# A change to a kernel

A Trainium2 kernel in raw Bass. Each change is traced through the code before it is run; then its result is given, and at the end why.

## The inputs

From the reference program:

~~~python
D_MODEL = 2048
BATCH = 1
SEQ = 256
DEPTH = 1
CHUNK = 64
N_MEM = 256
RMS_EPS = 1e-6
RW_HEADS = 16
RW_HEAD_DIM = 64
RW_WIDTH = RW_HEADS * RW_HEAD_DIM
RW_DECAY_LORA = 64
RW_AAA_LORA = 64
RW_GATE_LORA = 160
RW_GN_EPS = 64e-5
RW_COLS = 3 * RW_WIDTH + RW_DECAY_LORA + RW_AAA_LORA + RW_GATE_LORA
GDN_QK_HEADS = 4
GDN_V_HEADS = 8
GDN_HEAD_DIM = 128
GDN_QK_WIDTH = GDN_QK_HEADS * GDN_HEAD_DIM
GDN_V_WIDTH = GDN_V_HEADS * GDN_HEAD_DIM
GDN_CONV = 4
GDN_CONV_CH = 2 * GDN_QK_WIDTH + GDN_V_WIDTH
GDN_COLS = GDN_CONV_CH + GDN_V_WIDTH + 2 * GDN_V_HEADS
N_BRANCH = 2
BRANCH_WIDTH = 1024
GATE_COLS = N_BRANCH * D_MODEL
IN_COLS = RW_COLS + GDN_COLS + GATE_COLS
MEM_HEADS = 4
MEM_HEAD_DIM = D_MODEL // MEM_HEADS
D_FF = 5632
kernel_name = "rwkv7_gdn_macaron_hybrid"
~~~

The reference program's inputs, by name, type and shape:

~~~text
x: float32 [1, 256, 2048]
mem: float32 [1, 256, 2048]
ffn1_norm: float32 [1, 2048]
ffn1_w_gate: float32 [1, 2048, 5632]
ffn1_w_up: float32 [1, 2048, 5632]
ffn1_w_down: float32 [1, 5632, 2048]
mix_norm: float32 [1, 2048]
w_in: float32 [1, 2048, 10544]
rw_shift_mu: float32 [1, 3360]
rw_w0: float32 [1, 1024]
rw_w2: float32 [1, 64, 1024]
rw_a0: float32 [1, 1024]
rw_a2: float32 [1, 64, 1024]
rw_g2: float32 [1, 160, 1024]
rw_k_k: float32 [1, 1024]
rw_k_a: float32 [1, 1024]
rw_r_k: float32 [1, 16, 64]
rw_ln_w: float32 [1, 1024]
rw_ln_b: float32 [1, 1024]
gdn_conv_w: float32 [1, 4, 2048]
gdn_a_log: float32 [1, 8]
gdn_dt_bias: float32 [1, 8]
gdn_norm_w: float32 [1, 128]
w_lift: float32 [1, 2, 1024, 2048]
w_out: float32 [1, 2048, 2048]
mem_q_norm: float32 [1, 2048]
mem_kv_norm: float32 [1, 2048]
w_mq: float32 [1, 2048, 2048]
w_mk: float32 [1, 2048, 2048]
w_mv: float32 [1, 2048, 2048]
w_mo: float32 [1, 2048, 2048]
ffn2_norm: float32 [1, 2048]
ffn2_w_gate: float32 [1, 2048, 5632]
ffn2_w_up: float32 [1, 2048, 5632]
ffn2_w_down: float32 [1, 5632, 2048]
final_norm: float32 [2048]
~~~

## The kernel

This version passes the check below. Parts that the changes do not touch are left out, as marked.

~~~python
from contextlib import ExitStack
import concourse.bass as bass
from concourse import mybir
F32 = mybir.dt.float32
F32R = mybir.dt.float32r
ALU = mybir.AluOpType
ACT = mybir.ActivationFunctionType
AX_X = mybir.AxisListType.X
ds = bass.ds
P = 128
T = 256
TT = T // P
D = 2048
KT = D // P
F = 5632
FT = F // P
CW = 512
SK = 2
RING = 4
NFC = F // CW
NDC = D // CW
RMS_EPS = 1e-6
C = 64
NCH = T // C
# ... lines 25 to 28 left out
LORA = LORA_D + LORA_A + LORA_G
RW_COLS = 3 * RW + LORA
GH = 128
GHV = 8
# ... lines 33 to 39 left out
AUXW = LORA + 2 * GHV
MH = 4
MHD = D // MH
MHK = MHD // P
HALVES = 2
# ... lines 45 to 54 left out
    else:
        PRM[_entry[0]] = _at
        _at += _entry[1]
# ... lines 58 to 95 stand in the diff
    last = [None, None]
    def products(phase, n, nk, ups=None):
        out = []
        for c in range(n):
            k = nk[c % len(nk)]
            par = state["p"] % 2
            if ups is not None and c % 2 == 1:
                released = ("nat_ready", ups + c // 2 + 1)
            else:
                state["freed"][par] += 1
                released = (("pair_free0", "pair_free1")[par], state["freed"][par])
# ... lines 107 to 111 left out
        prods[phase] = out
    def turned(phase, n, split=True):
        turns[phase] = (state["t"], state["s"])
# ... lines 115 to 125 left out
    for hf in range(HALVES):
        products(f"gdn{hf}", 3, [KT])
    for hf in range(HALVES):
# ... lines 129 to 142 left out
def build(nc, A, stop=None):
    prods, turns = plan()
    with ExitStack() as ctx:
        sems = {}
        def sem(name):
            if name not in sems:
                sems[name] = ctx.enter_context(nc.semaphore(name))
            return sems[name]
        base = -(-nc.sbuf_base // 64) * 64
# ... lines 152 to 158 left out
        xhi = at("xhi", 64, [KT, T], F32R)
        xlo = at("xlo", 80, [KT, T], F32R)
        ident = at("ident", 96, [P])
# ... lines 162 to 172 left out
        hhi = at("hhi", AR, [FT, T], F32R)
        hlo = at("hlo", AR + 44, [FT, T], F32R)
        nat = at("nat", 193, [TT, CW])
        gs = at("gs", 197, [TT, CW])
        xf = at("xf", 201, [4, T])
        ss = at("ss", 205, [TT, NDC])
        ssum = at("ssum", 205.0625, [TT])
        rms = at("rms", 205.125, [TT])
        rstd = at("rstd", 205.1875, [TT])
# ... lines 182 to 184 left out
        pa = ctx.enter_context(nc.psum_tensor("pa", [P, 4, T], F32))
        pb = ctx.enter_context(nc.psum_tensor("pb", [P, 4, T], F32))
        def pair(par):
            return pp[:, 2 * par:2 * par + 2, :]
        LOADED = [sem(f"loaded{s}") for s in range(RING)]
        whi_ready, wlo_ready, slot_used = sem("whi_ready"), sem("wlo_ready"), sem("slot_used")
        nat_ready, turned, xf_ready = sem("nat_ready"), sem("turned"), sem("xf_ready")
# ... lines 192 to 197 stand in the diff
        def slot_of(base_slot, j, i=0):
            n = base_slot + j
            twice = sum(min(max((n - first) // RING + 1, 0), 2) for first in two_pieces)
            return n % RING, n + 16 * i, 16 * (n // RING + 1 + twice) + 64 * i
        def wait_pair(eng, need):
            if need is not None:
                eng.wait_ge(sem(need[0]), need[1])
        def load_slot(sp, src, base_slot, j, i=0, width=CW):
# ... lines 206 to 209 left out
            sp.dma_start(dst, src).then_inc(LOADED[s], 16)
        def split_hi(act, base_slot, j, i=0, width=CW):
            s, n, ld = slot_of(base_slot, j, i)
            act.wait_ge(LOADED[s], ld)
            if not (isinstance(n, int) and n < RING):
                act.wait_ge(slot_used, n - RING + 1)
            nc.scalar.activation(whi[:, s, :, 0:width], raw[:, s, :, 0:width], ACT.Copy).then_inc(whi_ready, 1)
        def split_lo(dve, base_slot, j, i=0, width=CW):
            s, n, _ = slot_of(base_slot, j, i)
# ... lines 219 to 228 stand in the diff
            pe.wait_ge(wlo_ready, n + 1)
            for kk in range(SK):
                k = j * SK + kk
                first, final = k == 0, k == pr["ns"] * SK - 1
                for tt in range(TT):
                    tok = slice(tt * P, (tt + 1) * P)
                    out = pp[:, 2 * pr["par"] + tt, 0:width]
                    w_hi, w_lo = whi[:, s, kk, 0:width], wlo[:, s, kk, 0:width]
                    nc.tensor.matmul(out, a_hi[:, k0 + k, tok], w_hi, start=first, stop=False)
                    nc.tensor.matmul(out, a_lo[:, k0 + k, tok], w_hi, start=False, stop=False)
                    mm = nc.tensor.matmul(out, a_hi[:, k0 + k, tok], w_lo, start=False, stop=final)
            mm.then_inc(slot_used, 1)
        BG = [pr for phase in ("gdn1", "rw0", "rw1", "gates") for pr in prods[phase]]
# ... lines 242 to 250 left out
        def bg_pe(pe, name):
            for n in range(at_pe[0], upto[name]):
                pr, j = BG[n // (KT // SK)], n % (KT // SK)
# ... lines 254 to 264 left out
        def spool_out(act, q, spool):
            pr = BG[q]
# ... lines 267 to 269 left out
            nc.scalar.activation(spool[:, :, :], pair(pr["par"]), ACT.Copy).then_inc(sem(pr["released"][0]), 1)
            act.wait_ge(sem(pr["released"][0]), pr["released"][1])
# ... lines 272 to 276 left out
        def turn(pe, t, src_ready=None):
            if src_ready is None:
                pe.wait_ge(nat_ready, t + 1)
            else:
                pe.wait_ge(*src_ready)
            if not (isinstance(t, int) and t == 0):
                pe.wait_ge(xf_ready, t)
            for kk in range(4):
                for tt in range(TT):
                    mm = nc.tensor.transpose(pa[:, kk, tt * P:(tt + 1) * P], nat[:, tt, kk * P:(kk + 1) * P], ident[:, :])
            mm.then_inc(turned, 1)
        def take(dve, t, s, gain=None):
            dve.wait_ge(turned, t + 1)
            if not (isinstance(s, int) and s == 0):
                dve.wait_ge(hi_ready, s)
                dve.wait_ge(x_ready, s)
            if gain is None:
                nc.vector.tensor_copy(xf[:, :, :], pa[:, :, :]).then_inc(xf_ready, 1)
            else:
                for kk in range(4):
                    op = nc.vector.tensor_scalar(xf[:, kk, :], pa[:, kk, :], prm[:, gain + kk:gain + kk + 1], None, ALU.mult)
                op.then_inc(xf_ready, 1)
        def x_hi(act, t, dst):
            act.wait_ge(xf_ready, t + 1)
            nc.scalar.activation(dst, xf[:, :, :], ACT.Copy).then_inc(hi_ready, 1)
        def x_lo(dve, s, dst_hi, dst_lo):
            dve.wait_ge(hi_ready, s + 1)
            nc.vector.tensor_tensor(dst_lo, xf[:, :, :], dst_hi.bitcast(F32), ALU.subtract).then_inc(x_ready, 1)
# ... lines 305 to 311 left out
        def norm_root(act, q):
            act.wait_ge(ms_ready, q + 1)
            nc.scalar.activation(rms[:, :], ssum[:, :], ACT.Sqrt, bias=epsn[:, 0:1], scale=1.0 / D).then_inc(rms_ready, 1)
        def norm_scale(dve, q):
# ... lines 316 to 343 stand in the diff
            chain[name] = chain.get(name, 0) + 1
            ins.then_inc(sem(name), 1)
            eng.wait_ge(sem(name), chain[name])
        dve_engine, act_engine, pool_engine = type(nc.vector), type(nc.scalar), type(nc.gpsimd)
        def ffn_load(sp, tag, w_gate, w_up, w_down):
            gu, dn = prods[tag + "gu"], prods[tag + "dn"]
            def chunk(i):
                for m, w in enumerate((w_gate, w_up)):
                    for j in range(KT // SK):
                        src = w[j * SK * P:(j + 1) * SK * P, ds(i * CW, CW)].rearrange("(k p) n -> p k n", p=P)
                        load_slot(sp, src, gu[m]["slot"], j, i)
# ... lines 355 to 357 left out
            for c in range(NDC):
                for j in range(FT // SK):
                    src = w_down[j * SK * P:(j + 1) * SK * P, c * CW:(c + 1) * CW].rearrange("(k p) n -> p k n", p=P)
                    load_slot(sp, src, dn[c]["slot"], j)
# ... lines 362 to 382 stand in the diff
            def chunk(i, first):
                for j in range(RING if first else 0, KT // SK):
                    split_hi(act, gu[0]["slot"], j, i)
                for j in range(KT // SK):
                    split_hi(act, gu[1]["slot"], j, i)
                    if j == 4:
                        if not first:
                            x_hi(act, t0 + i - 1, hhi[:, ds(4 * i - 4, 4), :])
                        act.wait_ge(slot_used, gu[0]["done"] + 16 * i)
                        act.wait_ge(nat_ready, t0 + i)
                        nc.scalar.activation(gs[:, :, :], pair(gu[0]["par"]), ACT.Silu).then_inc(sem(gu[0]["released"][0]), 1)
# ... lines 394 to 405 stand in the diff
        def ffn_dve(dve, tag):
            gu, dn = prods[tag + "gu"], prods[tag + "dn"]
            t0, s0 = turns[tag + "act"]
            def gated(i):
                dve.wait_ge(slot_used, gu[1]["done"] + 16 * i)
                dve.wait_ge(sem(gu[0]["released"][0]), gu[0]["released"][1] + i)
                dve.wait_ge(turned, t0 + i)
                nc.vector.tensor_tensor(nat[:, :, :], gs[:, :, :], pair(gu[1]["par"]), ALU.mult).then_inc(nat_ready, 1)
            def chunk(i, first):
                for j in range(RING if first else 0, KT // SK):
                    split_lo(dve, gu[0]["slot"], j, i)
                    if j == 4 and not first:
                        gated(i - 1)
                for j in range(KT // SK):
                    split_lo(dve, gu[1]["slot"], j, i)
                    if j == 2 and not first:
                        take(dve, t0 + i - 1, s0 + i - 1)
                    if j == 6 and not first:
                        x_lo(dve, s0 + i - 1, hhi[:, ds(4 * i - 4, 4), :], hlo[:, ds(4 * i - 4, 4), :])
# ... lines 425 to 438 stand in the diff
            dve.wait_ge(slot_used, pr["done"])
            hc = h[:, :, c * CW:(c + 1) * CW]
            nc.vector.scalar_tensor_tensor(hc, pair(pr["par"]), scale, hc, ALU.mult, ALU.add).then_inc(sem(pr["released"][0]), 1)
        auxt = at("auxt", AR, [3, T + 1])
        lora = at("lora", AR + 3.25, [3, T])
# ... lines 444 to 491 left out
        bonus = at("bonus", AR + 22.75, [4, T])
# ... lines 493 to 497 left out
        mhi = at("mhi", AR + 48, [KT, T], F32R)
        mlo = at("mlo", AR + 64, [KT, T], F32R)
# ... lines 500 to 506 left out
        pt_m = at("pt_m", AR + 84, [2, TT, T])
# ... lines 508 to 525 left out
        bank = [pa[:, 0:2, :], pa[:, 2:4, :], pb[:, 0:2, :], pb[:, 2:4, :]]
# ... lines 527 to 544 left out
            def mark(k):
                bg_pe(pe, f"inv{v}.{k}")
# ... lines 547 to 592 left out
        def invert_dve(dve, v, buf, out):
            a, b, c, d, e, f = buf
            def step(n, ins_of):
                dve.wait_ge(sem("inv_mm"), INV_MM * v + n)
                ins_of().then_inc(sem("inv_dve"), 1)
# ... lines 598 to 616 left out
        def mix_nat(dve, pr, m):
            dve.wait_ge(slot_used, pr["done"])
            if m > 0:
                dve.wait_ge(sem("mix_turned"), m)
            nc.vector.tensor_copy(nat[:, :, :], pair(pr["par"])).then_inc(sem(pr["released"][0]), 1)
# ... lines 622 to 629 left out
        def mix_take(dve, dst, m):
            dve.wait_ge(sem("mix_turned"), m + 1)
            nc.vector.tensor_copy(dst, pa[:, :, :]).then_inc(sem("mix_take"), 1)
# ... lines 633 to 639 stand in the diff
                nc.tensor.transpose(pa[:, 0, tok], nat[:, tt, 0:P], ident[:, :])
                nc.tensor.transpose(pa[:, 1, tok], nat[:, tt, P:2 * P], ident[:, :])
# ... lines 642 to 646 left out
            for tt in range(TT):
                tok = slice(tt * P, (tt + 1) * P)
                nc.tensor.transpose(pb[:, 2, 8 * tt:8 * tt + 8], gc_t[0:GHV, tok], ident[0:GHV, 0:GHV])
                mm = nc.tensor.transpose(pb[:, 2, 16 + 8 * tt:24 + 8 * tt], beta_t[0:GHV, tok], ident[0:GHV, 0:GHV])
# ... lines 651 to 656 stand in the diff
            v_.tensor_copy(nat[:, :, 0:AUXW], pair(AUX["par"])[:, :, 0:AUXW]).then_inc(sem(AUX["released"][0]), 1)
            link(dve, v_.memset(auxt[:, :, :], 0.0))
# ... lines 659 to 699 left out
                mix_turn(pe, 0, nat, (sem(g[0]["released"][0]), g[0]["released"][1]))
                multiply(pe, g[2], g[2]["free"], (xhi, xlo))
                mix_turn(pe, 1, nat, (sem(g[1]["released"][0]), g[1]["released"][1]))
# ... lines 703 to 787 left out
                nc.scalar.activation(zg[:, :, :], pair(g[2]["par"]), ACT.Silu).then_inc(sem(g[2]["released"][0]), 1)
# ... lines 789 to 850 left out
                        w = prm[:, PRM["conv"] + 16 * tap + tile:PRM["conv"] + 16 * tap + tile + 1]
# ... lines 852 to 933 left out
                dve.wait_ge(sem(g[2]["released"][0]), g[2]["released"][1])
# ... lines 935 to 1103 left out
        def rw_dve(dve, hf):
# ... lines 1105 to 1174 left out
            for k, (dst, lo, hi) in enumerate(((bn, 2, 4), (kn_r, 0, 2), (vn_r, 2, 4))):
                dve.wait_ge(sem("r_nat_turned"), 3 * hf + k + 1)
                src = (pa, pb)[lo // 2][:, :, :].rearrange("p a t -> p (a t)")
# ... lines 1178 to 1210 left out
            v_.tensor_tensor(yv, yv, mroot2[:, :].unsqueeze(2).to_broadcast([P, 16, RH]), ALU.subtract).then_inc(sem("r_cent"), 1)
# ... lines 1212 to 1222 left out
            v_.tensor_tensor(xf[:, :, :], xf[:, :, :], gt[:, :, :], ALU.mult).then_inc(sem("y_ready"), 1)
            dve.wait_ge(sem("y_ready"), HALVES + n)
# ... lines 1225 to 1227 left out
        def lift_pe(pe):
            L = prods["lift"]
            t0, s0 = turns["merged"]
            pe.wait_ge(sem("y_split"), 1)
            for c in range(NDC):
                multiply(pe, L[2 * c], L[2 * c]["free"], (yhi, ylo))
# ... lines 1234 to 1241 stand in the diff
            act.wait_ge(sem("gb_loaded"), 16 * (c + 1))
            nc.scalar.activation(gb[:, :, :], gb[:, :, :], ACT.Sigmoid).then_inc(sem("gates_ready"), 1)
        def lift_act(act):
            L = prods["lift"]
            t0, s0 = turns["merged"]
            act.wait_ge(sem("y_loaded"), 16)
            copy(act, yhi[:, :, :], yf[:, :, :]).then_inc(sem("y_hi"), 1)
            for c in range(NDC):
# ... lines 1250 to 1253 left out
                    gates_act(act, 0)
                for j in range(lb["ns"]):
                    split_hi(act, lb["slot"], j)
# ... lines 1257 to 1263 stand in the diff
            L = prods["lift"]
            t0, s0 = turns["merged"]
            v_ = nc.vector
            def branch(c, m, gate):
                pr = L[2 * c + m]
                dve.wait_ge(slot_used, pr["done"])
                dve.wait_ge(sem("gates_ready"), c + 1)
                v_.tensor_tensor(gate[:, :, :], gate[:, :, :], pair(pr["par"]), ALU.mult).then_inc(sem(pr["released"][0]), 1)
                dve.wait_ge(sem(pr["released"][0]), pr["released"][1])
            def merge(c):
                if c > 0:
                    dve.wait_ge(turned, t0 + c)
                else:
                    dve.wait_ge(sem("r_out_turned"), HALVES)
                v_.tensor_tensor(nat[:, :, :], ga[:, :, :], gb[:, :, :], ALU.add).then_inc(nat_ready, 1)
            dve.wait_ge(sem("y_hi"), 1)
            v_.tensor_tensor(ylo[:, :, :], yf[:, :, :], yhi[:, :, :].bitcast(F32), ALU.subtract).then_inc(sem("y_split"), 1)
            for c in range(NDC):
# ... lines 1282 to 1292 left out
                if c > 0:
                    x_lo(dve, s0 + c - 1, mhi[:, 4 * c - 4:4 * c, :], mlo[:, 4 * c - 4:4 * c, :])
            for j in range(RING):
# ... lines 1296 to 1320 stand in the diff
            pe.wait_ge(xf_ready, th + NDC)
            pe.wait_ge(sem(Q[NDC - 1]["released"][0]), Q[NDC - 1]["released"][1])
            for g in range(MH + 1):
                if g < MH:
# ... lines 1325 to 1327 left out
                    for tt in range(TT):
                        for kk in range(MHK):
                            mm = nc.tensor.matmul(sc[:, tt, :], qt[:, MHK * g + kk, tt * P:(tt + 1) * P], kt_m[:, MHK * g + kk, :],
                                                  start=(kk == 0), stop=(kk == MHK - 1))
# ... lines 1332 to 1338 stand in the diff
                                                     ident[:, :])
                    mm.then_inc(sem("p_turned"), 1)
                    pe.wait_ge(sem("p_t"), e + 1)
                    if e >= 2:
                        pe.wait_ge(sem("o_take"), e - 1)
                    out = pair(e % 2).rearrange("p a (b t) -> p (a b) t", t=T)
                    for kk in range(MHK):
                        for mt in range(TT):
# ... lines 1347 to 1364 stand in the diff
                        sumsq(act, h, 3, c - 1)
                        x_hi(act, tm + c - 1, xhi[:, 4 * c - 4:4 * c, :])
            for j in range(RING):
                split_hi(act, KV[0]["slot"], j)
            act.wait_ge(sem(O[3]["released"][0]), O[3]["released"][1])
# ... lines 1370 to 1387 left out
            for g in range(MH + 1):
                if g < MH:
                    act.wait_ge(sem("p_max"), g + 1)
                    for tt in range(TT):
                        op = nc.scalar.activation(pr_m[:, g % 2, tt, :], bank[2 + g % 2][:, tt, :], ACT.Exp, bias=nmx[:, g, tt:tt + 1],
                                                  scale=MHD ** -0.5, accum_out=den[:, g, tt:tt + 1])
                    op.then_inc(sem("p_exp"), 1)
                if g > 0:
                    act.wait_ge(sem("o_take"), g)
                    e = g - 1
                    copy(act, xhi[:, MHK * e:MHK * (e + 1), :], xf[:, :, :]).then_inc(sem("o_hi"), 1)
            for c in range(NDC):
                for j in range(RING if c == 0 else 0, KT // SK):
                    split_hi(act, MO[c]["slot"], j)
                    if c > 0 and j == 5:
                        act.wait_ge(sem(MO[c - 1]["released"][0]), MO[c - 1]["released"][1])
                        sumsq(act, h, 4, c - 1)
        def attn_dve(dve):
# ... lines 1406 to 1415 stand in the diff
                        take(dve, tm + c - 1, sm + c - 1, PRM["mem_kv_norm"] + 4 * (c - 1))
                        norm_chunk(dve, msb, c, tm + c)
                    if c > 0 and j == 7:
# ... lines 1419 to 1424 left out
            def k_nat(c):
                dve.wait_ge(slot_used, KV[c]["done"])
                dve.wait_ge(turned, tk + c)
                v_.tensor_copy(nat[:, :, :], pair(KV[c]["par"])).then_inc(nat_ready, 1)
                dve.wait_ge(nat_ready, tk + c + 1)
                dve.sem_inc(sem(KV[c]["released"][0]), 1)
            def plain(dst, t):
                dve.wait_ge(turned, t + 1)
                v_.tensor_copy(dst, pa[:, :, :]).then_inc(xf_ready, 1)
            def v_nat(c):
                dve.wait_ge(slot_used, KV[NDC + c]["done"])
                v_.tensor_copy(v_m[:, :, c * CW:(c + 1) * CW], pair(KV[NDC + c]["par"])).then_inc(sem(KV[NDC + c]["released"][0]), 1)
# ... lines 1437 to 1462 left out
            def q_nat(c):
                dve.wait_ge(slot_used, Q[c]["done"])
                dve.wait_ge(turned, th + c)
                v_.tensor_copy(nat[:, :, :], pair(Q[c]["par"])).then_inc(nat_ready, 1)
                dve.wait_ge(nat_ready, th + c + 1)
                dve.sem_inc(sem(Q[c]["released"][0]), 1)
# ... lines 1469 to 1475 left out
            for j in range(RING):
                split_lo(dve, MO[0]["slot"], j)
            plain(qt[:, 8:12, :], th + 2)
            q_nat(3)
            plain(qt[:, 12:16, :], th + 3)
            for g in range(MH + 1):
                if g < MH:
                    dve.wait_ge(sem("p_scores"), g + 1)
                    link(dve, v_.tensor_reduce(mx[:, g, :], bank[2 + g % 2], AX_X, ALU.max))
                    v_.tensor_scalar(nmx[:, g, :], mx[:, g, :], -MHD ** -0.5, None, ALU.mult).then_inc(sem("p_max"), 1)
                    dve.wait_ge(sem("p_exp"), g + 1)
                    link(dve, v_.reciprocal(rden[:, g, :], den[:, g, :]))
                    for tt in range(TT):
                        op = v_.tensor_scalar(pr_m[:, g % 2, tt, :], pr_m[:, g % 2, tt, :], rden[:, g, tt:tt + 1], None, ALU.mult)
                    op.then_inc(sem("p_norm"), 1)
                    dve.wait_ge(sem("p_turned"), g + 1)
                    v_.tensor_copy(pt_m[:, g % 2, :, :], bank[g % 2]).then_inc(sem("p_t"), 1)
                if g > 0:
                    e = g - 1
                    dve.wait_ge(sem("o_mm"), e + 1)
                    if e > 0:
                        dve.wait_ge(sem("o_hi"), e)
                        dve.wait_ge(sem("o_ready"), e)
                    v_.tensor_copy(xf[:, :, :], pair(e % 2).rearrange("p a (b t) -> p (a b) t", t=T)).then_inc(sem("o_take"), 1)
                    dve.wait_ge(sem("o_hi"), e + 1)
                    v_.tensor_tensor(xlo[:, MHK * e:MHK * (e + 1), :], xf[:, :, :], xhi[:, MHK * e:MHK * (e + 1), :].bitcast(F32),
                                     ALU.subtract).then_inc(sem("o_ready"), 1)
            for c in range(NDC):
                for j in range(RING if c == 0 else 0, KT // SK):
                    split_lo(dve, MO[c]["slot"], j)
                    if c > 0 and j == 4:
                        residual(dve, MO[c - 1], c - 1, 1.0)
# ... lines 1508 to 1514 left out
        def store_y(sp, tile, n):
            sp.wait_ge(sem("y_ready"), n)
            sp.dma_start(y_turned[tile:tile + 4].rearrange("k p t -> p k t"), xf[:, :, :]).then_inc(sem("y_stored"), 16)
        def last_sumsq(act, pr, q):
            act.wait_ge(sem(pr["released"][0]), pr["released"][1])
# ... lines 1520 to 1522 left out
        def _(pool):
            g = nc.gpsimd
            g.memset(nat[:, :, :], 0.0).then_inc(prm_clear, 1)
# ... lines 1526 to 1533 stand in the diff
            for c in range(2):
                rows = slice(c * C, (c + 1) * C)
                link(pool, g.memset(headones[rows, rows], 1.0))
                link(pool, g.affine_select(out=eye[rows, :], in_=eye[rows, :], compare_op=ALU.not_equal, fill=1.0, base=0,
                                           pattern=[[-1, C]], channel_multiplier=1))
                for mask, op, pattern in ((m_inc, ALU.is_ge, [[1, C]]), (m_up, ALU.is_gt, [[1, C]]),
                                          (m_upo, ALU.is_gt, [[16, C // 16], [0, 16]])):
                    link(pool, g.affine_select(out=mask[rows, :], in_=ones[rows, 0:C], compare_op=op, fill=0.0, base=0,
                                               pattern=pattern, channel_multiplier=-1))
# ... lines 1543 to 1546 left out
            g.affine_select(out=sel[0:GHV, :, :], in_=sel[0:GHV, :, :], compare_op=ALU.is_equal, fill=0.0, base=0,
                            pattern=[[-1, GHV], [0, P]], channel_multiplier=1).then_inc(consts_ready, 1)
# ... lines 1549 to 1570 left out
            for c in range(NDC):
                free = () if c == 0 else (("nat_ready", turns["merged"][0] + c),)
                if c == 0:
                    free = (("r_std", 2),)
# ... lines 1575 to 1583 left out
        def _(sp):
# ... lines 1585 to 1593 left out
            def weights(w, cols, pr, rows0=0):
                for j in range(pr["ns"]):
                    rows = slice(rows0 + j * SK * P, rows0 + (j + 1) * SK * P)
                    load_slot(sp, w[rows, cols].rearrange("(k p) n -> p k n", p=P), pr["slot"], j)
            w_in = A["w_in"][0]
            for j in range(KT // SK):
                rows = slice(j * SK * P, (j + 1) * SK * P)
# ... lines 1601 to 1604 left out
            for hf in range(HALVES):
                g = prods[f"gdn{hf}"]
                for j in range(KT // SK):
                    rows = slice(j * SK * P, (j + 1) * SK * P)
# ... lines 1609 to 1622 left out
            sp.wait_ge(slot_used, prods["lift"][-1]["done"])
# ... lines 1624 to 1636 left out
        def _(act):
            next_hi(act, "f1gu")
# ... lines 1639 to 1651 stand in the diff
            aux_act(act)
            for hf in range(HALVES):
# ... lines 1654 to 1656 left out
            next_hi(act, "lift")
            lift_act(act)
# ... lines 1659 to 1665 stand in the diff
        @block.vector
        def _(dve):
            dve.wait_ge(prm_turned, 1)
# ... lines 1669 to 1680 stand in the diff
            aux_dve(dve)
            for hf in range(HALVES):
# ... lines 1683 to 1685 left out
            next_lo(dve, "lift")
            lift_dve(dve)
# ... lines 1688 to 1694 stand in the diff
            dve.wait_ge(sem("fgain_loaded"), 16)
            for c in range(NDC):
                cols = slice(c * CW, (c + 1) * CW)
                for tt in range(TT):
                    op = nc.vector.scalar_tensor_tensor(h[:, tt, cols], h[:, tt, cols], rstd[:, tt:tt + 1], fgain[:, cols], ALU.mult, ALU.mult)
# ... lines 1700 to 1714 stand in the diff
            for hf in range(HALVES):
# ... lines 1716 to 1722 stand in the diff
        return v.rearrange("(m p) -> m p", p=P)
    mu = A["rw_shift_mu"][0]
# ... lines 1725 to 1754 left out
~~~

## The check

Each version is built for the chip and then run in the instruction-level simulator with its race detector on. The run must end, and the outputs must be finite and agree with the reference within bounds. A version can fail by a data race, a semaphore race, a deadlock, NaN or inf, wrong values, a read of memory that it has not written, or a refusal by the build. The simulator fills memory that was never written with NaN and refuses most reads of bytes that still belong to an earlier tile.

## Change 1, to the kernel above

~~~diff
--- before.py
+++ after.py
@@ -58,38 +58,48 @@
 NPRM = _at
 def background():
     marks = []
-    def mark(name, n):
-        marks.append((name, n))
-    def inversion(v, weights):
-        for k in range(10):
-            mark(f"inv{v}.{k + 1}", weights[k])
+    def section(key, names):
+        assert len(names) == len(SLOTS_BEHIND[key])
+        marks.extend(zip(names, SLOTS_BEHIND[key]))
+    def inversion(v):
+        section(f"inv{v}", [f"inv{v}.{k + 1}" for k in range(10)])
     for hf in range(HALVES):
-        for name, n in zip(("conv", "norms", "rows", "naturals", "mats"), W_GDN[hf]):
-            mark(f"gdn{hf}.{name}", n)
-        inversion(hf, W_INV[hf])
-        for c in range(NCH):
-            for name, n in zip(("ks", "vnew", "state"), W_GCH[hf]):
-                mark(f"gdn{hf}.{name}{c}", n)
-        mark(f"gdn{hf}.out", W_GOUT[hf])
+        section(f"gdn{hf}", [f"gdn{hf}.{name}" for name in ("conv", "norms", "rows", "naturals", "mats")])
+        inversion(hf)
+        section(f"gdn{hf}.chunks", [f"gdn{hf}.{name}{c}" for c in range(NCH) for name in ("ks", "vnew", "state")])
+        section(f"gdn{hf}.out", [f"gdn{hf}.out"])
     for hf in range(HALVES):
-        for name, n in zip(("lora", "g", "r", "k", "v", "shift", "kk", "tilde", "bonus", "nat"), W_RW[hf]):
-            mark(f"rw{hf}.{name}", n)
+        section(f"rw{hf}", [f"rw{hf}.{name}" for name in ("lora", "g", "r", "k", "v", "shift", "kk", "tilde", "bonus", "nat")])
         for tt in range(TT):
-            mark(f"rw{hf}.mats{tt}", W_RMATS[hf])
-            inversion(HALVES + TT * hf + tt, W_INV[HALVES + TT * hf + tt])
-        for c in range(NCH):
-            for name, n in zip(("r", "sa", "y"), W_RCH[hf]):
-                mark(f"rw{hf}.{name}{c}", n)
-        mark(f"rw{hf}.out", W_ROUT[hf])
+            section(f"rw{hf}.mats{tt}", [f"rw{hf}.mats{tt}"])
+            inversion(HALVES + TT * hf + tt)
+        section(f"rw{hf}.chunks", [f"rw{hf}.{name}{c}" for c in range(NCH) for name in ("r", "sa", "y")])
+        section(f"rw{hf}.out", [f"rw{hf}.out"])
     return marks
-W_GDN = [[8, 2, 2, 2, 2], [8, 2, 2, 2, 2]]
-W_INV = [[1] * 9 + [0]] * 2 + [[1] * 4 + [0] * 6] * 4
-W_GCH = [[1, 0, 1], [1, 0, 1]]
-W_GOUT = [2, 2]
-W_RW = [[1, 1, 1, 1, 1, 2, 2, 3, 2, 1], [1, 1, 1, 1, 1, 2, 2, 3, 2, 1]]
-W_RMATS = [1, 1]
-W_RCH = [[0, 1, 0], [0, 0, 0]]
-W_ROUT = [1, 0]
+SLOTS_BEHIND = {
+    "gdn0": [8, 2, 2, 2, 2],
+    "inv0": [1, 1, 1, 1, 1, 1, 1, 1, 1, 0],
+    "gdn0.chunks": [1, 0, 1, 1, 0, 1, 1, 0, 1, 1, 0, 1],
+    "gdn0.out": [2],
+    "gdn1": [8, 2, 2, 2, 2],
+    "inv1": [1, 1, 1, 1, 1, 1, 1, 1, 1, 0],
+    "gdn1.chunks": [1, 0, 1, 1, 0, 1, 1, 0, 1, 1, 0, 1],
+    "gdn1.out": [2],
+    "rw0": [1, 1, 1, 1, 1, 2, 2, 3, 2, 1],
+    "rw0.mats0": [1],
+    "inv2": [1, 1, 1, 1, 0, 0, 0, 0, 0, 0],
+    "rw0.mats1": [1],
+    "inv3": [1, 1, 1, 1, 0, 0, 0, 0, 0, 0],
+    "rw0.chunks": [0, 1, 0, 0, 1, 0, 0, 1, 0, 0, 1, 0],
+    "rw0.out": [1],
+    "rw1": [1, 1, 1, 1, 1, 2, 2, 3, 2, 1],
+    "rw1.mats0": [1],
+    "inv4": [1, 1, 1, 1, 0, 0, 0, 0, 0, 0],
+    "rw1.mats1": [1],
+    "inv5": [1, 1, 1, 1, 0, 0, 0, 0, 0, 0],
+    "rw1.chunks": [0, 0, 0, 0, 0, 0, 0, 0, 0, 0, 0, 0],
+    "rw1.out": [0],
+}
 def plan():
     prods, turns = {}, {}
     state = dict(p=0, slot=0, t=0, s=0, freed=[0, 0])
@@ -192,6 +202,7 @@
         hi_ready, x_ready = sem("hi_ready"), sem("x_ready")
         sumsq_ready, ms_ready, rms_ready = sem("sumsq_ready"), sem("ms_ready"), sem("rms_ready")
         x_loaded, prm_clear, prm_loaded = sem("x_loaded"), sem("prm_clear"), sem("prm_loaded")
+        rstd_ready, ident_ready = sem("rstd_ready"), sem("ident_ready")
         consts_ready, prm_turned, prm_ready, eps_ready = sem("consts_ready"), sem("prm_turned"), sem("prm_ready"), sem("eps_ready")
         stored = sem("stored")
         two_pieces = [prods[k][0]["slot"] for k in ("aux", "gdn0", "gdn1")]
@@ -219,10 +230,23 @@
             dve.wait_ge(whi_ready, n + 1)
             nc.vector.tensor_tensor(wlo[:, s, :, 0:width], raw[:, s, :, 0:width],
                                     whi[:, s, :, 0:width].bitcast(F32), ALU.subtract).then_inc(wlo_ready, 1)
-        def multiply(pe, pr, free, acts, i=0, width=CW, k0=0):
+        def multiply(pe, pr, free, acts, i=0, width=CW, k0=0, ahead_of=()):
             wait_pair(pe, free)
             for j in range(pr["ns"]):
+                for slot, step in ahead_of:
+                    if slot == j:
+                        step()
                 multiply_slot(pe, pr, j, acts, i, width, k0)
+        def multiply_normed(pe, pr, free, tag, width=CW):
+            t, s = turns[tag]
+            turn(pe, t)
+            wait_pair(pe, free)
+            for c in range(NDC):
+                if c + 1 < NDC:
+                    turn(pe, t + c + 1)
+                pe.wait_ge(x_ready, s + c + 1)
+                for j in range(2 * c, 2 * c + 2):
+                    multiply_slot(pe, pr, j, (xhi, xlo), width=width)
         def multiply_slot(pe, pr, j, acts, i=0, width=CW, k0=0):
             a_hi, a_lo = acts
             s, n, _ = slot_of(pr["slot"], j, i)
@@ -316,28 +340,33 @@
             dve.wait_ge(sumsq_ready, NDC * (q + 1))
             nc.vector.tensor_reduce(ssum[:, :], ss[:, :, :], AX_X, ALU.add).then_inc(ms_ready, 1)
             dve.wait_ge(rms_ready, q + 1)
-            link(dve, nc.vector.reciprocal(rstd[:, :], rms[:, :]))
+            nc.vector.reciprocal(rstd[:, :], rms[:, :]).then_inc(rstd_ready, 1)
+            dve.wait_ge(rstd_ready, q + 1)
         def norm_chunk(dve, src, c, t):
             if t > 0:
                 dve.wait_ge(turned, t)
             for tt in range(TT):
                 op = nc.vector.tensor_scalar(nat[:, tt, :], src[:, tt, c * CW:(c + 1) * CW], rstd[:, tt:tt + 1], None, ALU.mult)
             op.then_inc(nat_ready, 1)
-        def norm_dve(dve, q, src, tag, gain):
+        def norm_dve(dve, q, tag, gain):
             t, s = turns[tag]
             norm_scale(dve, q)
             for c in range(NDC):
-                norm_chunk(dve, src, c, t + c)
                 take(dve, t + c, s + c, PRM[gain] + 4 * c)
                 x_lo(dve, s + c, xhi[:, 4 * c:4 * c + 4, :], xlo[:, 4 * c:4 * c + 4, :])
-        def norm_act(act, q, tag):
+        def norm_act(act, q, src, tag):
             t, s = turns[tag]
             norm_root(act, q)
-            for c in range(NDC):
-                x_hi(act, t + c, xhi[:, 4 * c:4 * c + 4, :])
-        def norm_pe(pe, tag):
-            for c in range(NDC):
-                turn(pe, turns[tag][0] + c)
+            act.wait_ge(rstd_ready, q + 1)
+            for c in range(NDC + 1):
+                if c < NDC:
+                    if t + c > 0:
+                        act.wait_ge(turned, t + c)
+                    for tt in range(TT):
+                        op = nc.scalar.activation(nat[:, tt, :], src[:, tt, c * CW:(c + 1) * CW], ACT.Copy, scale=rstd[:, tt:tt + 1])
+                    op.then_inc(nat_ready, 1)
+                if c > 0:
+                    x_hi(act, t + c - 1, xhi[:, 4 * c - 4:4 * c, :])
         chain = {}
         def link(eng, ins):
             name = {dve_engine: "dve_chain", act_engine: "act_chain", pool_engine: "pool_chain"}[type(eng)]
@@ -362,21 +391,17 @@
         def ffn_pe(pe, tag):
             gu, dn = prods[tag + "gu"], prods[tag + "dn"]
             t0, s0 = turns[tag + "act"]
-            def chunk(i, first):
-                gate_free = gu[0]["free"] if first else (gu[0]["released"][0], gu[0]["released"][1] + i - 1)
-                up_free = gu[1]["free"] if first else ("nat_ready", t0 + i)
-                multiply(pe, gu[0], gate_free, (xhi, xlo), i)
-                if not first:
-                    turn(pe, t0 + i - 1)
-                multiply(pe, gu[1], up_free, (xhi, xlo), i)
-            pe.wait_ge(x_ready, turns[tag + "norm"][1] + NDC)
-            chunk(0, True)
+            multiply_normed(pe, gu[0], gu[0]["free"], tag + "norm")
+            multiply(pe, gu[1], gu[1]["free"], (xhi, xlo))
             with pe.Fori(1, NFC) as i:
-                chunk(i, False)
-            turn(pe, t0 + NFC - 1)
-            pe.wait_ge(x_ready, s0 + NFC)
-            for c in range(NDC):
-                multiply(pe, dn[c], dn[c]["free"], (hhi, hlo))
+                multiply(pe, gu[0], (gu[0]["released"][0], gu[0]["released"][1] + i - 1), (xhi, xlo), i)
+                turn(pe, t0 + i - 1)
+                multiply(pe, gu[1], ("nat_ready", t0 + i), (xhi, xlo), i)
+            pe.wait_ge(x_ready, s0 + NFC - 1)
+            for c in range(NDC):
+                late = ((RING, lambda: turn(pe, t0 + NFC - 1)),
+                        (FT // SK - 2, lambda: pe.wait_ge(x_ready, s0 + NFC))) if c == 0 else ()
+                multiply(pe, dn[c], dn[c]["free"], (hhi, hlo), ahead_of=late)
         def ffn_act(act, tag):
             gu, dn = prods[tag + "gu"], prods[tag + "dn"]
             t0, s0 = turns[tag + "act"]
@@ -394,12 +419,11 @@
             chunk(0, True)
             with act.Fori(1, NFC) as i:
                 chunk(i, False)
-            for j in range(RING):
-                split_hi(act, dn[0]["slot"], j)
-            x_hi(act, t0 + NFC - 1, hhi[:, 4 * NFC - 4:4 * NFC, :])
-            for c in range(NDC):
-                for j in range(RING if c == 0 else 0, FT // SK):
+            for c in range(NDC):
+                for j in range(FT // SK):
                     split_hi(act, dn[c]["slot"], j)
+                    if c == 0 and j == 7:
+                        x_hi(act, t0 + NFC - 1, hhi[:, 4 * NFC - 4:4 * NFC, :])
                     if c > 0 and j == 5:
                         act.wait_ge(sem(dn[c - 1]["released"][0]), dn[c - 1]["released"][1])
                         sumsq(act, h, 1 if tag == "f1" else 5, c - 1)
@@ -425,14 +449,15 @@
             chunk(0, True)
             with dve.Fori(1, NFC) as i:
                 chunk(i, False)
-            for j in range(RING):
-                split_lo(dve, dn[0]["slot"], j)
-            gated(NFC - 1)
-            take(dve, t0 + NFC - 1, s0 + NFC - 1)
-            x_lo(dve, s0 + NFC - 1, hhi[:, 4 * NFC - 4:4 * NFC, :], hlo[:, 4 * NFC - 4:4 * NFC, :])
-            for c in range(NDC):
-                for j in range(RING if c == 0 else 0, FT // SK):
+            for c in range(NDC):
+                for j in range(FT // SK):
                     split_lo(dve, dn[c]["slot"], j)
+                    if c == 0 and j == 3:
+                        gated(NFC - 1)
+                    if c == 0 and j == 6:
+                        take(dve, t0 + NFC - 1, s0 + NFC - 1)
+                    if c == 0 and j == 9:
+                        x_lo(dve, s0 + NFC - 1, hhi[:, 4 * NFC - 4:4 * NFC, :], hlo[:, 4 * NFC - 4:4 * NFC, :])
                     if c > 0 and j == 4:
                         residual(dve, dn[c - 1], c - 1, 0.5)
         def residual(dve, pr, c, scale):
@@ -633,7 +658,8 @@
             dve.wait_ge(sem("mix_take"), m + 1)
         AUX = prods["aux"][0]
         def aux_pe(pe):
-            multiply(pe, AUX, AUX["free"], (xhi, xlo), width=AUXW)
+            pe.wait_ge(consts_ready, 1)
+            multiply_normed(pe, AUX, AUX["free"], "mixnorm", width=AUXW)
             pe.wait_ge(sem(AUX["released"][0]), AUX["released"][1])
             for tt in range(TT):
                 tok = slice(tt * P, (tt + 1) * P)
@@ -651,6 +677,7 @@
             mm.then_inc(sem("scalars_turned"), 1)
         def aux_dve(dve):
             v_ = nc.vector
+            dve.wait_ge(consts_ready, 1)
             for cell, value in ((eps_q, RMS_EPS * GH), (eps_k, RMS_EPS), (eps_gn, RW_GN_EPS), (one_c, 1.0)):
                 link(dve, v_.memset(cell, value))
             dve.wait_ge(slot_used, AUX["done"])
@@ -1234,8 +1261,7 @@
                 if c > 0:
                     turn(pe, t0 + c - 1)
                 multiply(pe, L[2 * c + 1], L[2 * c + 1]["free"], (yhi, ylo), k0=8)
-            turn(pe, t0 + NDC - 1)
-            pe.wait_ge(x_ready, s0 + NDC)
+            pe.wait_ge(x_ready, s0 + 2)
         def gates_act(act, c):
             act.wait_ge(sem("ga_loaded"), 16 * (c + 1))
             nc.scalar.activation(ga[:, :, :], ga[:, :, :], ACT.Sigmoid)
@@ -1257,7 +1283,7 @@
                 if c > 0:
                     x_hi(act, t0 + c - 1, mhi[:, 4 * c - 4:4 * c, :])
                     gates_act(act, c)
-            for j in range(RING):
+            for j in range(6):
                 split_hi(act, prods["out"][0]["slot"], j)
             x_hi(act, t0 + NDC - 1, mhi[:, 12:16, :])
         def lift_dve(dve):
@@ -1296,25 +1322,30 @@
                 split_lo(dve, prods["out"][0]["slot"], j)
             branch(NDC - 1, 1, gb)
             merge(NDC - 1)
+            for j in (4, 5):
+                split_lo(dve, prods["out"][0]["slot"], j)
             take(dve, t0 + NDC - 1, s0 + NDC - 1)
             x_lo(dve, s0 + NDC - 1, mhi[:, 12:16, :], mlo[:, 12:16, :])
         def attn_pe(pe):
             O, KV, Q, MO = prods["out"], prods["mkv"], prods["mq"], prods["mo"]
             tm, tk, tq, th = (turns[k][0] for k in ("memnorm", "mk", "qnorm", "mq"))
-            for c in range(NDC):
-                multiply(pe, O[c], O[c]["free"], (mhi, mlo))
+            tg, sg = turns["merged"]
+            def chunks(s, *which):
+                return tuple((2 * c, lambda c=c: pe.wait_ge(x_ready, s + c + 1)) for c in which)
+            for c in range(NDC):
+                late = ((RING, lambda: turn(pe, tg + NDC - 1)),) + chunks(sg, 2, 3) if c == 0 else ()
+                multiply(pe, O[c], O[c]["free"], (mhi, mlo), ahead_of=late)
                 turn(pe, tm + c)
-            pe.wait_ge(x_ready, turns["memnorm"][1] + NDC)
             for c in range(2 * NDC):
-                multiply(pe, KV[c], KV[c]["free"], (xhi, xlo))
+                late = chunks(turns["memnorm"][1], 0, 1, 2, 3) if c == 0 else ()
+                multiply(pe, KV[c], KV[c]["free"], (xhi, xlo), ahead_of=late)
                 if 1 <= c <= NDC:
                     turn(pe, tk + c - 1)
                 if c > NDC:
                     turn(pe, tq + c - NDC - 1)
-            turn(pe, tq + NDC - 1)
-            pe.wait_ge(x_ready, turns["qnorm"][1] + NDC)
-            for c in range(NDC):
-                multiply(pe, Q[c], Q[c]["free"], (mhi, mlo))
+            for c in range(NDC):
+                late = ((RING, lambda: turn(pe, tq + NDC - 1)),) + chunks(turns["qnorm"][1], 0, 1, 2, 3) if c == 0 else ()
+                multiply(pe, Q[c], Q[c]["free"], (mhi, mlo), ahead_of=late)
                 if c > 0:
                     turn(pe, th + c - 1)
             turn(pe, th + NDC - 1)
@@ -1332,7 +1363,14 @@
                     mm.then_inc(sem("p_scores"), 1)
                 if g > 0:
                     e = g - 1
-                    pe.wait_ge(sem("p_norm"), e + 1)
+                    if e < MH - 1:
+                        pe.wait_ge(sem("p_norm"), e + 1)
+                    if e == MH - 1:
+                        pe.wait_ge(sem("o_take"), MH - 1)
+                        pe.wait_ge(sem("o_ready"), MH - 2)
+                        for j in range(RING):
+                            multiply_slot(pe, MO[0], j, (xhi, xlo))
+                        pe.wait_ge(sem("p_norm"), e + 1)
                     for mt in range(TT):
                         for tt in range(TT):
                             mm = nc.tensor.transpose(bank[e % 2][:, mt, tt * P:(tt + 1) * P], pr_m[:, e % 2, tt, mt * P:(mt + 1) * P],
@@ -1347,18 +1385,23 @@
                             mm = nc.tensor.matmul(out[:, kk, :], v_m[:, mt, e * MHD + kk * P:e * MHD + (kk + 1) * P],
                                                   pt_m[:, e % 2, mt, :], start=(mt == 0), stop=(mt == TT - 1))
                     mm.then_inc(sem("o_mm"), 1)
-            pe.wait_ge(sem("o_ready"), MH)
-            for c in range(NDC):
+            for j in range(RING, KT // SK):
+                if j % 2 == 0:
+                    pe.wait_ge(sem("o_ready"), j // 2 + 1)
+                multiply_slot(pe, MO[0], j, (xhi, xlo))
+            for c in range(1, NDC):
                 multiply(pe, MO[c], MO[c]["free"], (xhi, xlo))
         def attn_act(act):
             O, KV, Q, MO = prods["out"], prods["mkv"], prods["mq"], prods["mo"]
             tm, tk, tq, th = (turns[k][0] for k in ("memnorm", "mk", "qnorm", "mq"))
+            split_hi(act, O[0]["slot"], 6)
+            split_hi(act, O[0]["slot"], 7)
             act.wait_ge(sem("mem_loaded"), 16 * TT)
             for c in range(NDC):
                 sumsq(act, msb, 2, c)
             norm_root(act, 2)
             for c in range(NDC):
-                for j in range(RING if c == 0 else 0, KT // SK):
+                for j in range(KT // SK if c == 0 else 0, KT // SK):
                     split_hi(act, O[c]["slot"], j)
                     if c > 0 and j == 5:
                         act.wait_ge(sem(O[c - 1]["released"][0]), O[c - 1]["released"][1])
@@ -1406,10 +1449,12 @@
             O, KV, Q, MO = prods["out"], prods["mkv"], prods["mq"], prods["mo"]
             (tm, sm), (tk, _), (tq, sq), (th, _) = (turns[k] for k in ("memnorm", "mk", "qnorm", "mq"))
             v_ = nc.vector
+            split_lo(dve, O[0]["slot"], 6)
+            split_lo(dve, O[0]["slot"], 7)
             norm_scale(dve, 2)
             norm_chunk(dve, msb, 0, tm)
             for c in range(NDC):
-                for j in range(RING if c == 0 else 0, KT // SK):
+                for j in range(KT // SK if c == 0 else 0, KT // SK):
                     split_lo(dve, O[c]["slot"], j)
                     if c > 0 and j == 4:
                         residual(dve, O[c - 1], c - 1, 1.0)
@@ -1526,8 +1571,9 @@
             pool.wait_ge(prm_clear, 1)
             link(pool, g.memset(epsn[:, :], RMS_EPS))
             link(pool, g.memset(ident[:, :], 0.0))
-            link(pool, g.affine_select(out=ident[:, :], in_=ident[:, :], compare_op=ALU.not_equal, fill=1.0, base=0,
-                                       pattern=[[-1, P]], channel_multiplier=1))
+            g.affine_select(out=ident[:, :], in_=ident[:, :], compare_op=ALU.not_equal, fill=1.0, base=0,
+                            pattern=[[-1, P]], channel_multiplier=1).then_inc(ident_ready, 1)
+            pool.wait_ge(ident_ready, 1)
             link(pool, g.memset(ones[:, :], 1.0))
             link(pool, g.memset(headones[:, :], 0.0))
             link(pool, g.memset(eye[:, :], 0.0))
@@ -1639,13 +1685,14 @@
             act.wait_ge(x_loaded, 16 * TT)
             for c in range(NDC):
                 sumsq(act, h, 0, c)
-            act.wait_ge(consts_ready, 1)
-            norm_act(act, 0, "f1norm")
+            act.wait_ge(ident_ready, 1)
+            act.wait_ge(prm_turned, 1)
+            norm_act(act, 0, h, "f1norm")
             ffn_act(act, "f1")
             for j in range(RING):
                 split_hi(act, AUX["slot"], j, width=AUXW)
             last_sumsq(act, prods["f1dn"][3], 1)
-            norm_act(act, 1, "mixnorm")
+            norm_act(act, 1, h, "mixnorm")
             for j in range(RING, KT // SK):
                 split_hi(act, AUX["slot"], j, width=AUXW)
             next_hi(act, "gdn0")
@@ -1659,7 +1706,7 @@
             attn_act(act)
             next_hi(act, "f2gu")
             last_sumsq(act, prods["mo"][3], 4)
-            norm_act(act, 4, "f2norm")
+            norm_act(act, 4, h, "f2norm")
             ffn_act(act, "f2")
             last_sumsq(act, prods["f2dn"][3], 5)
             norm_root(act, 5)
@@ -1669,12 +1716,12 @@
             nc.vector.tensor_copy(prm[:, 0:NPRM], pb[:, :, :].rearrange("p a b -> p (a b)")[:, 0:NPRM]).then_inc(prm_ready, 1)
             dve.wait_ge(prm_ready, 1)
             next_lo(dve, "f1gu")
-            norm_dve(dve, 0, h, "f1norm", "ffn1_norm")
+            norm_dve(dve, 0, "f1norm", "ffn1_norm")
             ffn_dve(dve, "f1")
             for j in range(RING):
                 split_lo(dve, AUX["slot"], j, width=AUXW)
             residual(dve, prods["f1dn"][3], 3, 0.5)
-            norm_dve(dve, 1, h, "mixnorm", "mix_norm")
+            norm_dve(dve, 1, "mixnorm", "mix_norm")
             for j in range(RING, KT // SK):
                 split_lo(dve, AUX["slot"], j, width=AUXW)
             next_lo(dve, "gdn0")
@@ -1688,7 +1735,7 @@
             attn_dve(dve)
             next_lo(dve, "f2gu")
             residual(dve, prods["mo"][3], 3, 1.0)
-            norm_dve(dve, 4, h, "f2norm", "ffn2_norm")
+            norm_dve(dve, 4, "f2norm", "ffn2_norm")
             ffn_dve(dve, "f2")
             residual(dve, prods["f2dn"][3], 3, 0.5)
             norm_scale(dve, 5)
@@ -1700,15 +1747,12 @@
                 op.then_inc(sem("out_ready"), 1)
         @block.tensor
         def _(pe):
-            pe.wait_ge(consts_ready, 1)
+            pe.wait_ge(ident_ready, 1)
             pe.wait_ge(prm_loaded, 16 * len(PRM))
             for g in range(2):
                 mm = nc.tensor.transpose(pb[:, g // 2, g * P:(g + 1) * P], nat[:, g, 0:P], ident[:, :])
             mm.then_inc(prm_turned, 1)
-            norm_pe(pe, "f1norm")
             ffn_pe(pe, "f1")
-            norm_pe(pe, "mixnorm")
-            pe.wait_ge(x_ready, turns["mixnorm"][1] + NDC)
             aux_pe(pe)
             for hf in range(HALVES):
                 gdn_pe(pe, hf)
@@ -1716,7 +1760,6 @@
                 rw_pe(pe, hf)
             lift_pe(pe)
             attn_pe(pe)
-            norm_pe(pe, "f2norm")
             ffn_pe(pe, "f2")
 def prm_sources(A):
     def rows(v):
~~~

### Trace

1. Hunks in order.
   - `background()` reads `SLOTS_BEHIND` in place of the `W_*` lists.
   - New semaphores `rstd_ready` and `ident_ready`.
   - `multiply` gains `ahead_of`. `multiply_normed` interleaves `turn` with slots, waiting on `x_ready`.
   - `norm_scale` signals `rstd_ready`. Writing `nat` moves from `norm_dve` to `norm_act`.
   - `ffn_pe`, `ffn_act` and `ffn_dve` push the last activation chunk into the first down product.
   - `aux_pe` and `aux_dve` wait on `consts_ready`.
   - The lift tail and `attn_pe` delay the last `merged` and `qnorm` turns into the next product.
   - In the attention loop, four slots of `MO[0]` run before the last head's transposes, behind `o_take` and `o_ready`. The later `MO[0]` slots wait on `o_ready`.
   - `attn_act` and `attn_dve` split O slots 6 and 7 early.
   - Pool signals `ident_ready`; hunks in the scalar, vector and tensor streams follow.

2. Does the slot schedule change? `gdn0` was 8,2,2,2,2 and still is. Chunks were `[1, 0, 1]` per chunk, now 1,0,1 four times in the order `ks`, `vnew`, `state`. `rw0.chunks` repeats 0,1,0; `inv2` to `inv5` hold four ones. Both forms sum to 125 with the same names in the same order, so the marks are identical.

3. Can `multiply_normed` stall? For `f1norm`, PE does `turn(t)`, then at c = 0 `turn(t+1)`, which needs `nat_ready` t+2 and `xf_ready` t+1. ACT writes chunk 1 after `turned` t+1, from turn 0; DVE's `take` 0 supplies `xf_ready`. `x_ready` s+1 follows from ACT's `x_hi` 0 and DVE's `x_lo` 0. Slots 0 to 3 were split by the prefetch. At c = 2, turn 3 is issued before slot 4, so ACT and DVE can finish the norm and go on to split slot 4. No cycle. The `rstd` read on ACT sits behind `act.wait_ge(rstd_ready, q + 1)`. The first write of `nat` follows `prm_turned`, so the parameter rows in `nat` have been read.

4. Does the new `ffn` tail hold? PE's last `turn` stands at j = 4 of `dn[0]`. DVE's `gated(10)` follows its split of slot 3, which needs no turn. ACT's `x_hi` follows split 7, needing ring use of slot 3, already multiplied. `x_lo` follows split 9, needing slots 4 and 5 used, and those come after the turn with h tiles below 40. The final wait precedes slot 20, whose k tiles are 40 and 41; the last chunk starts at 40. The indices agree.

5. Does the lift tail hold? O slots 0 to 3 read k tiles 0 to 7, chunks 0 and 1, covered by `s0 + 2`. The turn stands before slot 4; DVE's splits 4 and 5 need only slots 0 and 1 used, and `merge` is issued before them. Chunk waits stand at slots 4 and 6. It closes. The KV and Q waits use the same `(2 * c, ...)` form; part of the DVE side there is left out.

6. What data do the early `MO[0]` slots need? Slots 0 to 3 read k tiles 0 to 7, heads 0 and 1, so `o_ready` ≥ 2 matches. Which half of `pp` is `MO[0]` on? The parity depends on left-out lines of `plan`, so it stays undecided here. The wait `pe.wait_ge(sem("o_take"), MH - 1)` asks for 3, that is, head 2 taken.

7. Can `o_take` reach 3 at that point? The only printed increment is in `attn_dve`, under `if g > 0`, with e = g − 1. Count 1 comes at g = 1, count 2 at g = 2, count 3 at g = 3 for e = 2. The DVE order within one g is:
   - `dve.wait_ge(sem("p_scores"), g + 1)`, then `p_max`, `p_exp`, `p_norm`;
   - `dve.wait_ge(sem("p_turned"), g + 1)`, then the copy giving `p_t`;
   - only after that `o_mm`, and the copy that increments `o_take`.
   
   These lines are printed without a gap and the diff leaves them alone. The DVE wait stands in its own stream, and the Trainium skill states that each engine has its own instruction stream and that they synchronise only through semaphores.

8. Run the loop by hand.
   - PE g = 0: scores 0. DVE g = 0 reaches `p_norm` 1 and waits for `p_turned` 1.
   - PE g = 1: scores 1, e = 0: `p_norm` 1, transposes, `p_turned` 1, `p_t` 1, `o_mm` 1. DVE then begins g = 1, reaches `p_norm` 2 and waits for `p_turned` 2.
   - PE g = 2: scores 2, e = 1: `p_turned` 2. DVE copies, takes head 0: `o_take` 1. It begins g = 2, reaches `p_norm` 3 and waits for `p_turned` 3.
   - PE g = 3: scores 3, e = 2: `p_norm` 3, `p_turned` 3, `p_t` 3, `o_take` ≥ 1, `o_mm` 3. DVE takes head 1: `o_take` 2. It begins g = 3, reaches `p_norm` 4 and waits for `p_turned` 4.
   - PE g = 4: no scores, e = 3 = MH − 1. The first wait is `o_take` ≥ 3, and the value is 2.

   The fourth `p_turned` increment is `mm.then_inc(sem("p_turned"), 1)` after the e = 3 transposes, which stand behind PE's `o_take` wait. The third `o_take` stands behind DVE's `p_turned` ≥ 4.

9. Could anything break the cycle? ACT only waits on `o_take` (`act.wait_ge(sem("o_take"), g)`), so it adds nothing; at g = 3 it needs `o_take` 3 and stops too. `p_turned` is incremented nowhere else in the printed lines. The former code at e = 3 waited on `p_norm` 4, then, after the transposes, on `p_t` 4 and on `o_take` ≥ 2, which is met. So the extra count of one closes the loop, whatever the timing.

10. Remaining places. `ident_ready` covers the identity used by the first transposes, and `aux_pe` regains `consts_ready` before the tables that follow. `epsn` is written before `ident` on Pool, through `link`, so ACT's `ident_ready` wait covers it. The undecided parity in step 6 would matter only past the stop.

11. Weighing: the norm, feed-forward and lift rearrangements close. The attention loop has a cycle between PE (`o_take` ≥ 3 before the transposes of head 3) and DVE (`p_turned` ≥ 4 before the take of head 2), certain on every schedule. The forecast is a run that stops in the last head of memory attention.

Verdict before the run: it deadlocks (chance of passing: 3 in 100).

### Result

The version deadlocked.

~~~text
DeadlockException: Deadlock detected!
simulate(): machine quiescent with 8 timeline(s) still parked — deadlock:
  Core 0: DVE waits for PE, PE waits for DVE.
  The program has branches, so an instruction said to be still to come may never run.
  Core 0: DVE is stuck at I-6376 (TensorCopy, kernel.py:1537): p_turned (Sem230) is 3 and must be >= 4. PE I-16146 (Matmult, kernel.py:1376) would add 1, but comes 52 instructions after I-16090, where PE is stuck.
  Core 0: PE is stuck at I-16090 (EventSemaphore, just before kernel.py:261): o_take (Sem197) is 2 and must be >= 3. DVE I-6380 (TensorCopy, kernel.py:1544) would add 1, but comes 2 instructions after I-6376, where DVE is stuck; 1 more instruction would add to it.
  Core 0: ACT is stuck at I-3619 (Activation, kernel.py:558): o_take (Sem197) is 2 and must be >= 3. DVE I-6380 (TensorCopy, kernel.py:1544) would add 1, but comes 2 instructions after I-6376, where DVE is stuck; 1 more instruction would add to it.
  Core 0: PL is stuck at I-288 (DMACopy, kernel.py:1628): slot_used (Sem106) is 592 and must be >= 800. PE I-16102 (Matmult, kernel.py:263) would add 1, but comes 12 instructions after I-16090, where PE is stuck; 151 more instructions would add to it.
  Core 0: SP is stuck at I-1321 (DMACopy, kernel.py:221): wlo_ready (Sem105) is 596 and must be >= 597. DVE I-6390 (TensorTensor, kernel.py:231) would add 1, but comes 7 instructions after I-6376, where DVE is stuck; 147 more instructions would add to it.
~~~

## Trying a fix

Step 8 found it: PE holds `o_take` at 2 of 3, DVE `p_turned` at 3 of 4. `MO[0]` needs a pair only head 1 used, already taken. Moving head 3 to the other pair allows `o_take` 2 without overwriting whichever half `MO[0]["par"]` names.

~~~diff
--- before.py
+++ after.py
@@ -1367,5 +1367,5 @@
                         pe.wait_ge(sem("p_norm"), e + 1)
                     if e == MH - 1:
-                        pe.wait_ge(sem("o_take"), MH - 1)
+                        pe.wait_ge(sem("o_take"), MH - 2)
                         pe.wait_ge(sem("o_ready"), MH - 2)
                         for j in range(RING):
@@ -1379,6 +1379,6 @@
                     pe.wait_ge(sem("p_t"), e + 1)
                     if e >= 2:
-                        pe.wait_ge(sem("o_take"), e - 1)
-                    out = pair(e % 2).rearrange("p a (b t) -> p (a b) t", t=T)
+                        pe.wait_ge(sem("o_take"), e - 1 if e < MH - 1 else e)
+                    out = pair(MO[0]["par"] if e == 1 else 1 - MO[0]["par"]).rearrange("p a (b t) -> p (a b) t", t=T)
                     for kk in range(MHK):
                         for mt in range(TT):
@@ -1542,5 +1542,6 @@
                         dve.wait_ge(sem("o_hi"), e)
                         dve.wait_ge(sem("o_ready"), e)
-                    v_.tensor_copy(xf[:, :, :], pair(e % 2).rearrange("p a (b t) -> p (a b) t", t=T)).then_inc(sem("o_take"), 1)
+                    o_pair = pair(MO[0]["par"] if e == 1 else 1 - MO[0]["par"])
+                    v_.tensor_copy(xf[:, :, :], o_pair.rearrange("p a (b t) -> p (a b) t", t=T)).then_inc(sem("o_take"), 1)
                     dve.wait_ge(sem("o_hi"), e + 1)
                     v_.tensor_tensor(xlo[:, MHK * e:MHK * (e + 1), :], xf[:, :, :], xhi[:, MHK * e:MHK * (e + 1), :].bitcast(F32),
~~~

DVE reaches `o_take` 2 and `o_ready` 2 before its wait for `p_turned` 4, so the early slots can run and the transposes follow. Head 3 shares head 2's pair and waits for `o_take` 3, which DVE can reach after `p_t` 4. `MO[1]` follows `o_ready` 4. The new risk is a race or wrong values in the later feed-forward part, which the stop hid; its first instance ran, so a pass is likely. Chance of passing: 86 in 100.

The patched version passed the check.

The pass confirms that, with the pairs as patched, `o_take` 2 suffices for the early `MO[0]` slots and that no later fault stopped the check; the patched version was not run on a chip. The patch cures the fault and keeps the early slots, but head 3's product now waits for `o_take` 3. "a pair only head 1 used" holds only as patched: before, `pair(e % 2)` gave each pair two heads, and the parity stands in left-out lines. Whether head 3 moves rests on that parity too: if `MO[0]["par"]` is 0, heads 0 to 2 change pairs and head 3 keeps its own.

## Why change 1 failed

The deciding rule is in the code: the next increment that each wait needs stands behind the other wait. The Trainium skill's page on hangs lists an unsatisfiable set of semaphore waits as a cause of hangs, so a chip would hang too (not run). Before the change, PE waited for `p_norm` 4, issued the transposes, and only afterwards asked for `o_take` ≥ 2.

The trace in hindsight. The forecast was right. Steps 7 and 8 decided it, and their hand count holds. Step 9's "the extra count of one closes the loop" holds only with the place of the wait: behind the transposes, `o_take` ≥ 3 can be met, and the patched version waits for it there before head 3's product. Step 6's parity of `MO[0]` rests on left-out lines of `plan`; neither the deadlock nor the pass settles it, since the patched version picks the pairs from `MO[0]["par"]`. Step 3's prefetch and the KV and Q part of step 5 also rest partly on left-out lines; the patched version ran through them to the end.

To carry over. When a wait is added or moved ahead of a step, find the increment that reaches its count and list the waits before that increment on its own engine. If one of them can be met only by an increment that now stands behind the new wait, directly or through the waits of further engines, the program cannot end.
